# A change to a kernel

A Trainium2 kernel in raw Bass. Each change is traced through the code before it is run; then its result is given, and at the end why.

## The inputs

From the reference program:

~~~python
D_MODEL = 1024
BATCH = 1
SEQ = 256
DEPTH = 1
CHUNK = 64
SB_HEAD_DIM = 64
SB_HEADS = 4
SB_WIDTH = SB_HEADS * SB_HEAD_DIM
Q_BLOCK = 128
SUB = 32
POOL_WINDOWS = (2, 4, 8, 16)
POOL_GROUPS = len(POOL_WINDOWS)
POOL_WIDTH = D_MODEL - SB_WIDTH
POOL_GROUP_DIM = POOL_WIDTH // POOL_GROUPS
N_BRANCHES = 2
IN_WIDTH = 3 * SB_WIDTH + POOL_WIDTH + N_BRANCHES * D_MODEL
N_EXPERTS = 32
TOP_K = 4
D_EXPERT = D_MODEL
SWIGLU_LIMIT = 7.0
SWIGLU_ALPHA = 1.702
EXPERT_BLOCK = 256
NORM_EPS = 1e-6
kernel_name = "hybrid_stickbreak_pool_moe_encoder"
_drawn_inputs = setup_inputs
def setup_inputs(seed: int = 0) -> dict:
    key = jax.random.key(seed)
    ks = jax.random.split(key, 24)
    L, D = DEPTH, D_MODEL
    def nrm(k, shape, scale):
        return jax.random.normal(k, shape, jnp.float32) * scale
    return {
        "x": nrm(ks[0], (BATCH, SEQ, D), 1.0),
        "c": nrm(ks[1], (BATCH, D), 1.0),
        "ada_w": nrm(ks[2], (L, D, 6 * D), 0.5 * D ** -0.5),
        "ada_b": nrm(ks[3], (L, 6 * D), 0.01),
        "pre1_g": 1.0 + nrm(ks[4], (L, D), 0.05),
        "post1_g": 1.0 + nrm(ks[5], (L, D), 0.05),
        "pre2_g": 1.0 + nrm(ks[6], (L, D), 0.05),
        "post2_g": 1.0 + nrm(ks[7], (L, D), 0.05),
        "w_in": nrm(ks[8], (L, D, IN_WIDTH), D ** -0.5),
        "pool_w": nrm(ks[9], (L, POOL_GROUPS, POOL_GROUP_DIM, POOL_GROUP_DIM), POOL_GROUP_DIM ** -0.5),
        "pool_b": nrm(ks[10], (L, POOL_GROUPS, POOL_GROUP_DIM), 0.01),
        "pool_scale": 1.0 + nrm(ks[11], (L, POOL_GROUPS, POOL_GROUP_DIM), 0.1),
        "w_br_attn": nrm(ks[12], (L, SB_WIDTH, D), SB_WIDTH ** -0.5),
        "w_br_pool": nrm(ks[13], (L, POOL_WIDTH, D), POOL_WIDTH ** -0.5),
        "w_out": nrm(ks[14], (L, D, D), D ** -0.5),
        "router_w": nrm(ks[15], (L, D, N_EXPERTS), D ** -0.5),
        "router_b": nrm(ks[16], (L, N_EXPERTS), 0.01),
        "w_gu": nrm(ks[17], (L, N_EXPERTS, D, 2 * D_EXPERT), D ** -0.5),
        "b_gu": nrm(ks[18], (L, N_EXPERTS, 2 * D_EXPERT), 0.01),
        "w_dn": nrm(ks[19], (L, N_EXPERTS, D_EXPERT, D), D_EXPERT ** -0.5),
        "b_dn": nrm(ks[20], (L, N_EXPERTS, D), 0.01),
    }
def setup_inputs(seed=0):
    import zlib
    import numpy as np
    out = dict(_drawn_inputs(seed))
    spreads = {}
    factors = {'post2_g': 4.141, 'pool_b': 2.732, 'b_gu': 8.0, 'b_dn': 8.0}
    for name, (base, spread) in spreads.items():
        noise = np.random.default_rng([zlib.crc32(name.encode()), seed]).standard_normal(out[name].shape)
        drawn = base * np.exp(spread * noise) if base else spread * noise
        out[name] = __import__('jax').numpy.asarray(drawn.astype(out[name].dtype))
    for name, factor in factors.items():
        out[name] = (out[name] * factor).astype(out[name].dtype)
    return out
~~~

## The kernel

This version passes the check below. Parts that the changes do not touch are left out, as marked.

~~~python
# ... lines 1 to 6 stand in the diff
DB = D // P
BANK = 512
HEADS, HD = 4, 64
ATTN_W = HEADS * HD
POOL_W = D - ATTN_W
WINDOWS = (2, 4, 8, 16)
GROUP = POOL_W // len(WINDOWS)
PB = POOL_W // P
IN_W = 3 * ATTN_W + POOL_W + 2 * D
EXPERTS, TOP_K = 32, 4
F = D
CAP = 64
CHUNKS = SEQ // CAP
MAX_CHUNKS = EXPERTS + SEQ * TOP_K // CAP
# ... lines 21 to 32 stand in the diff
for _name, _count in (("ada_b", 6 * DB), ("pre1_g", DB), ("post1_g", DB), ("pre2_g", DB),
                      ("post2_g", DB), ("c", DB), ("pool_b", PB), ("pool_scale", PB)):
# ... lines 35 to 52 stand in the diff
          w_br_attn, w_br_pool, w_out, router_w, router_b, w_gu, b_gu, w_dn, b_dn, consts, out):
    f32, i32, u32, f32r = mybir.dt.float32, mybir.dt.int32, mybir.dt.uint32, mybir.dt.float32r
# ... lines 55 to 58 left out
    with ctx:
        def sb(name, shape, dt=f32):
            return ctx.enter_context(nc.sbuf_tensor(name, shape, dt))
        def sem(name):
            return ctx.enter_context(nc.semaphore(name))
        ring = sb("ring", [P, RING, SLOT_W])
        with nc.sbuf_tensor("act_hi", [P, DB, SEQ], f32r) as act_hi, \
                nc.sbuf_tensor("act_lo", [P, DB, SEQ], f32r) as act_lo, \
                nc.sbuf_tensor("w_hi", [P, PAIRS, PART_W], f32r) as w_hi, \
# ... lines 68 to 74 stand in the diff
        hT = sb("hT", [P, DB, SEQ])
        vu = sb("vu", [P, TT, D])
# ... lines 77 to 85 stand in the diff
        rw_sb = sb("rw_sb", [P, DB, EXPERTS])
        rb_sb = sb("rb_sb", [1, EXPERTS])
        modrow = sb("modrow", [P, BANK])
        mod = sb("mod", [P, 6 * DB])
        fac = sb("fac", [P, 4, DB])
        csig = sb("csig", [P, DB])
        cact = sb("cact", [P, DB, 32])
        stat = sb("stat", [P, 16])
# ... lines 94 to 100 left out
        logit0 = sb("logit0", [P, EXPERTS])
# ... lines 102 to 113 stand in the diff
            return cols[:, lo + a:(lo + b if b is not None else hi)]
        ident, ones = k("ident"), k("ones")
        band0 = k("band0").rearrange("p (g t) -> p g t", t=SEQ)
# ... lines 117 to 128 stand in the diff
        diag = area2[:, 0:1024].rearrange("p (b n) -> p b n", n=P)
        junk = area2[:, 3072:4096]
# ... lines 131 to 138 left out
        g_min, g_sig = area[:, 1408:1920], area[:, 1920:2432]
        u_clip, g_act, act_sb = area[:, 2432:2944], area[:, 2944:3456], area[:, 3456:3968]
# ... lines 141 to 146 stand in the diff
        const_in, rows_in, x_in, poolw_in, router_in, bias_in = map(
# ... lines 148 to 153 stand in the diff
        names = ("rows_turned", "cols_ready", "csig_ready", "cact_ready", "squares_ready", "var_ready",
                 "std_ready", "rstd_ready", "xhat_ready", "x_turned", "modrow_ready",
# ... lines 156 to 159 left out
                 "diag_ready", "spread_done", "spread_ready", "x1_ready",
                 "xn2_ready", "x2_turned", "h2_ready", "logit_done", "logit_ready", "exp_ready",
# ... lines 162 to 168 stand in the diff
                 "pick_turned", "pickT_ready", "scattered", "acc_ready")
        m = {n: sem(n) for n in names}
        block = ctx.enter_context(nc.Block())
        def slot_of(u):
            return ring[:, u % RING, :]
        def part_of(p):
# ... lines 175 to 200 stand in the diff
            if t == 0:
                engine.wait_ge(s["in_done"], n)
            else:
                used(engine, "w_in", 2 * n + 1)
        def branch_done(engine, semaphore, name, i, t, h):
            if (t, h) != (1, 1):
                engine.wait_ge(semaphore, 2 * t + h + 1)
# ... lines 208 to 210 left out
        def _(sp):
            sp.dma_start(const[:, 0:CONST_FIRST], consts[:, 0:CONST_FIRST]).then_inc(const_in, 16)
            sp.dma_start(x_sb[:, :, :], x[0].rearrange("(t p) n -> p t n", p=P)).then_inc(x_in, 16)
            sp.wait_ge(rows_in, 16 * len(ROWS))
            ada_v = ada_w[0].rearrange("(k p) n -> p k n", p=P)
            win_v = w_in[0].rearrange("(k p) n -> p k n", p=P)
            for u, (name, i) in enumerate(MIX_UNITS):
# ... lines 218 to 225 left out
                else:
                    w = {"br_attn": w_br_attn, "br_pool": w_br_pool, "w_out": w_out}[name]
                    dst = dst.rearrange("p (k n) -> p k n", n=D)
# ... lines 229 to 253 stand in the diff
            sp.wait_ge(x_in, 16 * (1 + TT))
        @block.tensor
        def _(pe):
            mm = nc.tensor.matmul
            def arrived(u):
                pe.wait_ge(unit_in[u % RING], 16 * (u // RING + 1))
# ... lines 260 to 264 left out
            def project_split(name, i, bank, n_k):
                for half, whi, wlo in parts_of(name, i):
                    kk = 2 * i + half
                    for t in range(TT):
                        at = slice(t * P, (t + 1) * P)
                        for h in range(2):
                            o, ws = ps[:, bank + 2 * t + h, :], slice(h * BANK, (h + 1) * BANK)
                            mm(o, act_hi[:, kk, at], whi[:, ws], start=(kk == 0), stop=False)
                            mm(o, act_hi[:, kk, at], wlo[:, ws], start=False, stop=False)
                            last = mm(o, act_lo[:, kk, at], whi[:, ws], start=False, stop=(kk == n_k - 1))
# ... lines 275 to 288 stand in the diff
                for i in range(4):
                    last = mm(view[:, i, :], modrow[:, i * P:(i + 1) * P], k("quad"), start=True, stop=True)
                last.then_inc(s["modcol_done"], 1)
# ... lines 292 to 296 left out
            pe.wait_ge(const_in, 16)
# ... lines 298 to 300 left out
            for t in range(TT):
                pe.wait_ge(s["xhat_ready"], t + 1)
                for b in range(DB):
# ... lines 304 to 310 stand in the diff
                for q, whi, wlo in parts_of("w_in", half):
                    pe.wait_ge(act_lo_ready, 2 * half + q + 1)
                    for k2 in range(2):
                        kk = 4 * half + 2 * q + k2
# ... lines 315 to 322 left out
            def in_block(n):
                for half in range(2):
                    for q, whi, wlo in parts_of("w_in", 2 * n + half):
                        for t in range(TT):
                            at = slice(t * P, (t + 1) * P)
                            o = ps[:, 2 * ((n - 1) % 2) + t, :]
                            for k2 in range(2):
                                kk = 4 * half + 2 * q + k2
# ... lines 331 to 350 left out
            pe.wait_ge(s["vu_ready"], 2)
# ... lines 352 to 358 stand in the diff
                mm(ps[:, 4 + par, :].rearrange("p (b q) -> p b q", b=2)[:, :, P:SEQ], k("ones_neg"), sp1[:, par],
# ... lines 360 to 393 left out
            for g in (0, 2, 1, 3):
                if g == 1:
                    pe.wait_ge(s["even_done"], 1)
                for ob, olo, ohi in parts(g):
                    d0 = ob * P + olo - g * GROUP
                    ins = parts(g)
                    for n, (ib, ilo, ihi) in enumerate(ins):
                        last = mm(ps[olo:ohi, 5 + ob // 2, (ob % 2) * SEQ:(ob % 2 + 1) * SEQ],
                                  poolw_sb[ilo:ihi, ib, d0:d0 + ohi - olo], mixT[ilo:ihi, ib, :],
                                  start=(n == 0), stop=(n == len(ins) - 1))
# ... lines 404 to 411 stand in the diff
                for h in range(2):
# ... lines 413 to 417 left out
            last.then_inc(unit_used, 1)
            pe.wait_ge(act_lo_ready, 5)
# ... lines 420 to 446 stand in the diff
                    last = nc.tensor.transpose(xT_ps[:, b, t * P:(t + 1) * P], x_sb[:, t, b * P:(b + 1) * P], ident)
# ... lines 448 to 492 left out
            def scatter(g):
                ge(pe, m["ye_ready"], g)
                ge(pe, m["pickT_ready"], g)
                for t in range(TT):
                    for h in range(2):
# ... lines 498 to 504 stand in the diff
                    last = nc.tensor.transpose(ps[:, TURN, j * P:(j + 1) * P], act_sb[:, j * P:(j + 1) * P], ident)
                    if release and j == 0:
# ... lines 507 to 513 stand in the diff
                        pe.wait_ge(unit_in[at], count)
                    w = slot_at(at).rearrange("p (k n) -> p k n", n=D)
                    lhs = actT[:, fb % 4, (fb // 4) * CAP:(fb // 4 + 1) * CAP]
                    for h in range(2):
                        last = mm(ps[CAP * h:CAP * h + CAP, DOWN, :], lhs, w[:, fb % 2, h * BANK:(h + 1) * BANK],
                                  start=(fb == 0), stop=(fb == DB - 1))
# ... lines 520 to 526 stand in the diff
                    pe.wait_ge(bias_in, 32)
                for n, (o, c0) in enumerate(outs):
                    last = mm(o, esel[:, :], bgu_sb[:, c0:c0 + BANK], start=True, stop=False)
# ... lines 530 to 536 stand in the diff
                        if release and kk and n == 0:
                            last.then_inc(unit_used, 1)
                    if kk == 1:
                        if not first:
# ... lines 541 to 573 stand in the diff
            A = nc.scalar.activation
            steps = [0]
            def link(ins):
                steps[0] += 1
                ins.then_inc(s["act_step"], 1)
                act.wait_ge(s["act_step"], steps[0])
# ... lines 580 to 588 left out
            def load_table(func):
# ... lines 590 to 597 stand in the diff
                act.dma_start(bgu_sb[:, :], b_gu[0]).then_inc(bias_in, 16)
                act.dma_start(bdn_sb[:, :], b_dn[0]).then_inc(bias_in, 16)
            def square_sums(src, at, done):
                for t in range(TT):
                    link(A(junk, src[:, t, :], ACT.Square, accum_out=stat[:, at + t:at + t + 1]))
                nc.scalar.activation(stat[:, 12:13], stat[:, at:at + 1], ACT.Copy).then_inc(s[done], 1)
            def std(n, at):
                act.wait_ge(s["var_ready"], n)
                A(stat[:, at:at + TT], stat[:, at:at + TT], ACT.Sqrt).then_inc(s["std_ready"], 1)
            def normed(n, at, src, dst, done):
                act.wait_ge(s["rstd_ready"], n)
                for t in range(TT):
                    A(dst[:, t, :], src[:, t, :], ACT.Copy, scale=stat[:, at + t:at + t + 1]).then_inc(s[done], 1)
            act.wait_ge(const_in, 16)
# ... lines 612 to 617 left out
            A(csig[:, :], col("c"), ACT.Sigmoid).then_inc(s["csig_ready"], 1)
            def split_hi(*which):
                for p in which:
                    u, raw = part_of(p)
                    if p % 2 == 0:
                        act.wait_ge(unit_in[u % RING], 16 * (u // RING + 1))
                    ge(act, pair_used, p - PAIRS + 1)
                    A(w_hi[:, p % PAIRS, :], raw, ACT.Copy).then_inc(hi_ready, 1)
            act.wait_ge(s["x_turned"], 1)
            act.wait_ge(s["mod_ready"], 1)
            for b in range(4, DB):
                last = A(hT[:, b, :], xT_ps[:, b, :], ACT.Identity, scale=fac[:, 0, b:b + 1], bias=mod[:, b:b + 1])
            link(last)
            for c2 in range(4):
                if c2 < 2:
                    act.wait_ge(s["h_low_ready"], c2 + 1)
# ... lines 634 to 640 stand in the diff
                    act.wait_ge(s["q_done"], 1)
                else:
# ... lines 643 to 648 stand in the diff
            act.wait_ge(s["z_done"], 1)
            A(e0v, z0, ACT.Abs).then_inc(s["act_step"], 1)
            A(e1v, z1, ACT.Abs).then_inc(s["act_step"], 1)
# ... lines 652 to 656 left out
            A(stat[:, 13:14], stat[:, 0:1], ACT.Copy).then_inc(s["sp_part"], 1)
# ... lines 658 to 668 left out
            A(a0, z0.rearrange("p a (b q) -> p a b q", b=2), ACT.Exp).then_inc(s["a_ready"], 1)
            A(a1, z1.rearrange("p a (b q) -> p a b q", b=2), ACT.Exp).then_inc(s["a_ready"], 1)
            split_hi(23, 24, 25)
# ... lines 672 to 678 stand in the diff
            split_hi(30)
# ... lines 680 to 685 stand in the diff
                    .then_inc(act_hi_ready, 1)
# ... lines 687 to 690 left out
            A(junk, y_ps[:, 0, :], ACT.Square, accum_out=stat[:, 2:3]).then_inc(s["y0_squared"], 1)
            act.wait_ge(s["y1_spread"], 1)
            act.wait_ge(s["y0_squared"], 1)
# ... lines 694 to 701 stand in the diff
            A(stat[:, 12:13], stat[:, 4:5], ACT.Copy).then_inc(s["squares_ready"], 1)
            std(3, 4)
            act.wait_ge(s["x2_turned"], 1)
            A(hT[:, 4:8, :], xT_ps[:, 4:8, :], ACT.Copy).then_inc(s["h2_ready"], 1)
# ... lines 706 to 710 left out
            A(top_e[:, :, :], top_f[:, :, :], ACT.Exp).then_inc(s["exp_ready"], 1)
            load_table(ACT.Sigmoid)
            def back(g, end=False):
                act.wait_ge(m["gmin_ready"], g)
                A(g_sig, g_min, ACT.Sigmoid, scale=ALPHA).then_inc(m["sig_ready"], 1)
# ... lines 716 to 725 left out
            def more_chunks(e):
                b0 = act.value_load(base[0:1, bass.ds(e, 1)], min_val=0, max_val=MAX_CHUNKS)
# ... lines 728 to 739 left out
            with act.Fori(1, EXPERTS) as e:
                b0 = act.value_load(base[0:1, bass.ds(e, 1)], min_val=1, max_val=MAX_CHUNKS)
# ... lines 742 to 746 left out
            for t in range(TT):
                act.wait_ge(s["ysum_ready"], t + 1)
                link(A(junk, yacc[:, t, :], ACT.Square, accum_out=stat[:, 6 + t:7 + t]))
            A(stat[:, 12:13], stat[:, 6:7], ACT.Copy).then_inc(s["squares_ready"], 1)
            std(4, 6)
        @block.gpsimd
        def _(pool):
# ... lines 754 to 765 stand in the diff
            steps = [0]
            def link(ins):
                steps[0] += 1
                ins.then_inc(s["dve_step"], 1)
                dve.wait_ge(s["dve_step"], steps[0])
# ... lines 771 to 774 left out
            def rstd(n, at, done=True):
                dve.wait_ge(s["std_ready"], n)
                ins = V.reciprocal(stat[:, at:at + TT], stat[:, at:at + TT])
                if done:
                    ins.then_inc(s["rstd_ready"], 1)
                else:
                    link(ins)
            def over(ap, n):
                return ap.unsqueeze(2).broadcast_to([ap.shape[0], ap.shape[1], n])
# ... lines 784 to 788 left out
            dve.wait_ge(s["cols_ready"], 1)
# ... lines 790 to 796 stand in the diff
                link(V.tensor_tensor(mod[:, 16 * j:16 * j + 16], ps[:, bank, 0:16], col("ada_b", 16 * j, 16 * j + 16),
                                     ALU.add))
            def factor(f, at, gain, plus):
                return V.scalar_tensor_tensor(out=fac[:, f, :], in0=mod[:, at:at + DB], scalar=plus, in1=col(gain),
                                              op0=ALU.add, op1=ALU.mult)
            def split_lo(*which):
                for p in which:
                    dve.wait_ge(hi_ready, p + 1)
                    V.tensor_tensor(w_lo[:, p % PAIRS, :], part_of(p)[1], w_hi[:, p % PAIRS, :].bitcast(f32),
                                    ALU.subtract).then_inc(lo_ready, 1)
            def act_lo_from(n, src, a, b):
                dve.wait_ge(act_hi_ready, n)
                V.tensor_tensor(act_lo[:, a:b, :], src, act_hi[:, a:b, :].bitcast(f32), ALU.subtract)\
                    .then_inc(act_lo_ready, 1)
# ... lines 811 to 813 left out
            V.tensor_copy(stat[:, 14:15], stat[:, 0:1]).then_inc(s["mod_ready"], 1)
# ... lines 815 to 843 left out
            V.tensor_copy(mixT, ps[:, 5:8, :].rearrange("p k (b t) -> p (k b) t", t=SEQ)).then_inc(s["mixT_ready"], 1)
            split_lo(*range(27, 31))
            dve.wait_ge(s["pool_done"], 1)
            for b in range(PB):
                last = V.tensor_scalar(poolT[:, b, :], ps[:, 5 + b // 2, (b % 2) * SEQ:(b % 2 + 1) * SEQ],
# ... lines 849 to 854 stand in the diff
                for h in range(2):
                    branch_done(dve, s["brA_done"], "br_attn", 0, t, h)
                    V.tensor_tensor(merged[:, t, h * BANK:(h + 1) * BANK], ps[:, 2 * t + h, :],
                                    gates[:, t, h * BANK:(h + 1) * BANK], ALU.mult).then_inc(s["brA_ready"], 1)
            split_lo(32, 33)
            for t in range(TT):
                for h in range(2):
                    branch_done(dve, s["brP_done"], "br_pool", 2, t, h)
                    link(V.tensor_tensor(prod[:, h, :], ps[:, 4 + 2 * t + h, :],
# ... lines 864 to 877 stand in the diff
            def spread_read(n, bank):
# ... lines 879 to 890 stand in the diff
            V.tensor_tensor(yspread[:, 1, :], y_ps[:, 1, :], spread[:, :], ALU.mult).then_inc(s["y1_spread"], 1)
# ... lines 892 to 895 left out
            dve.wait_ge(s["y1_spread"], 1)
# ... lines 897 to 911 stand in the diff
                V.scalar_tensor_tensor(out=logit[:, t, :], in0=ps[:, 5, t * EXPERTS:(t + 1) * EXPERTS],
                                       scalar=stat[:, 4 + t:5 + t], in1=logit0[:, :], op0=ALU.mult, op1=ALU.add)\
                    .then_inc(s["logits_here"], 1)
            for t in range(TT):
                dve.wait_ge(s["logits_here"], t + 1)
                V.max(top_v[:, t, :], logit[:, t, :]).then_inc(s["max_here"], 1)
            for t in range(TT):
                dve.wait_ge(s["max_here"], t + 1)
# ... lines 920 to 923 left out
                last = V.tensor_tensor(hot[:, t], k("expert").unsqueeze(1).broadcast_to([P, TOP_K, EXPERTS]),
                                       over(top_g[:, t, :], EXPERTS), ALU.is_equal)
# ... lines 926 to 994 left out
            def more_chunks(e):
                b0 = dve.value_load(base[0:1, bass.ds(e, 1)], min_val=0, max_val=MAX_CHUNKS)
# ... lines 997 to 1006 left out
            with dve.Fori(1, EXPERTS) as e:
                b0 = dve.value_load(base[0:1, bass.ds(e, 1)], min_val=1, max_val=MAX_CHUNKS)
# ... lines 1009 to 1073 left out
~~~

## The check

Each version is built for the chip and then run in the instruction-level simulator with its race detector on. The run must end, and the outputs must be finite and agree with the reference within bounds. A version can fail by a data race, a semaphore race, a deadlock, NaN or inf, wrong values, a read of memory that it has not written, or a refusal by the build. The simulator fills memory that was never written with NaN and refuses most reads of bytes that still belong to an earlier tile.

## Change 1, to the kernel above

~~~diff
--- before.py
+++ after.py
@@ -1,6 +1,7 @@
 import concourse.bass as bass
 from concourse import mybir
 from contextlib import ExitStack
+import math
 P = 128
 SEQ, D = 256, 1024
 TT = SEQ // P
@@ -21,12 +22,13 @@
 LIMIT, ALPHA, EPS = 7.0, 1.702, 1e-6
 CONSTS = {}
 _at = 0
-for _name, _width in (("ident", P), ("ones", P), ("quad", 4), ("tri_neg", P), ("ones_neg", P), ("before", P),
-                      ("band0", len(WINDOWS) * SEQ), ("band1", len(WINDOWS) * P),
+for _name, _width in (("ident", P), ("ones", P), ("quad", 4), ("tri_neg", P), ("ones_neg", P),
+                      ("band0", len(WINDOWS) * SEQ), ("band1", len(WINDOWS) * P), ("before", P),
                       ("slot", CHUNKS * P), ("expert", EXPERTS), ("before_e", EXPERTS + 1), ("passed", CHUNKS - 1)):
     CONSTS[_name] = (_at, _at + _width)
     _at += _width
 CONST_W = _at
+N_BANDS = CONSTS["band1"][1] - CONSTS["tri_neg"][0]
 CONST_FIRST = CONSTS["quad"][1]
 ROWS = {}
 _at = 0
@@ -35,18 +37,27 @@
     ROWS[_name] = (_at, _at + _count)
     _at += _count
 N_ROWS = _at
-RING, LATE, SLOT_W = 7, 5, 2048
-SLOTS = RING + LATE
-MIX_UNITS = ([("ada0", k) for k in range(DB)] + [("w_in", i) for i in range(2 * IN_W // BANK)]
-             + [("br_attn", 0)] + [("br_pool", i) for i in range(3)]
-             + [("ada1", k) for k in range(DB)] + [("ada2", k) for k in range(DB // 2)]
-             + [("w_out", i) for i in range(4)] + [("ada2", k) for k in range(DB // 2, DB)])
+RING, LATE, EXTRA, SLOT_W = 7, 5, 4, 2048
+SLOTS = RING + LATE + EXTRA
+POOL_ADA = [(f"ada{j}", k) for j in (1, 2) for k in range(DB)]
+MIX_UNITS = [("ada0", k) for k in range(DB)] + [("w_in", i) for i in range(2)]
+_weights = ([("w_in", i) for i in range(2, 2 * IN_W // BANK)] + [("br_attn", 0)]
+            + [("br_pool", i) for i in range(3)] + [("w_out", i) for i in range(4)])
+for _i, _unit in enumerate(_weights):
+    MIX_UNITS += [_unit] + POOL_ADA[_i:_i + 1]
 N_MIX = len(MIX_UNITS)
 GU_UNITS, DN_UNITS = DB, 4
-assert GU_UNITS + DN_UNITS == SLOTS
+UNITS = GU_UNITS + DN_UNITS
+assert UNITS == RING + LATE
+ROUND = SLOTS // math.gcd(UNITS, SLOTS)
+TURNS = UNITS // math.gcd(UNITS, SLOTS)
+assert EXPERTS % ROUND == 0
 SPLIT_UNITS = [u for u, (name, _) in enumerate(MIX_UNITS) if name in ("w_in", "br_pool", "w_out")]
 PARTS, PART_W, PAIRS = 2 * len(SPLIT_UNITS), SLOT_W // 2, 3
-N_DIRECT = N_MIX - len(SPLIT_UNITS)
+POOL_UNITS = [MIX_UNITS.index(unit) for unit in POOL_ADA]
+DIRECT_UNITS = [u for u in range(N_MIX) if u not in SPLIT_UNITS + POOL_UNITS]
+N_DIRECT = len(DIRECT_UNITS)
+BEFORE_MASKS = (5, 9)
 def unit_of(name, i):
     return MIX_UNITS.index((name, i))
 def build(nc, x, c, ada_w, ada_b, pre1_g, post1_g, pre2_g, post2_g, w_in, pool_w, pool_b, pool_scale,
@@ -68,7 +79,7 @@
                 nc.sbuf_tensor("w_lo", [P, PAIRS, PART_W], f32r) as w_lo:
             pass
         late = sb("late", [P, LATE, SLOT_W])
-        const = sb("const", [P, CONST_W])
+        const = sb("const", [P, CONST_W + SLOT_W - N_BANDS])
         rows = sb("rows", [N_ROWS, P])
         cols = sb("cols", [P, N_ROWS])
         x_sb = sb("x_sb", [P, TT, D])
@@ -77,9 +88,7 @@
         merged = sb("merged", [P, TT, D])
         area = sb("area", [P, 4096])
         area2 = sb("area2", [P, 3 * 1536])
-        qkT = sb("qkT", [P, 4, SEQ])
-        attnT = sb("attnT", [P, 2, SEQ])
-        poolw_sb = sb("poolw_sb", [P, PB, GROUP])
+        area3 = sb("area3", [P, 6 * SEQ + PB * GROUP])
         spread = sb("spread", [P, D])
         bgu_sb = sb("bgu_sb", [EXPERTS, 2 * F])
         bdn_sb = sb("bdn_sb", [EXPERTS, D])
@@ -102,12 +111,13 @@
         mask = sb("mask", [P, TT, EXPERTS])
         gate = sb("gate", [P, TT, EXPERTS])
         rank = sb("rank", [P, TT, EXPERTS])
-        gateT = sb("gateT", [EXPERTS, SEQ])
         nchunk = sb("nchunk", [EXPERTS, 4])
         base = sb("base", [1, 3 * EXPERTS + 1], i32)
-        esel = sb("esel", [EXPERTS, CAP])
+        bands_end = CONSTS["band1"][1]
         def k(name):
             a, b = CONSTS[name]
+            if a >= bands_end:
+                a, b = a + SLOT_W - N_BANDS, b + SLOT_W - N_BANDS
             return const[:, a:b]
         def col(name, a=0, b=None):
             lo, hi = ROWS[name]
@@ -117,12 +127,19 @@
         band1 = k("band1").rearrange("p (g t) -> p g t", t=P)
         slot = k("slot").rearrange("p (c s) -> p c s", s=P)
         gates = area[:, :].rearrange("p (t n) -> p t n", t=TT)
+        qkT = area3[:, 0:4 * SEQ].rearrange("p (b t) -> p b t", t=SEQ)
+        attnT = area3[:, 4 * SEQ:6 * SEQ].rearrange("p (b t) -> p b t", t=SEQ)
+        poolw_sb = area3[:, 6 * SEQ:].rearrange("p (b d) -> p b d", d=GROUP)
+        bands_at = CONSTS["tri_neg"][0]
+        extra = [area2[:, 1024:3072], area3[:, 0:SLOT_W], const[:, bands_at:bands_at + SLOT_W],
+                 vu.rearrange("p t n -> p (t n)")]
         xhat = merged
         sp0 = area2[:, 0:1024].rearrange("p (a b q) -> p a b q", a=2, b=2)
         sp1 = area2[:, 1024:1536].rearrange("p (a b q) -> p a b q", a=2, b=2)
         e0, e1 = area2[:, 1536:2560], area2[:, 2560:3072]
         a0 = area2[:, 3072:4096].rearrange("p (a b q) -> p a b q", a=2, b=2)
         a1 = area2[:, 4096:4608].rearrange("p (a b q) -> p a b q", a=2, b=2)
+        ada_sum = [None, merged.rearrange("p t n -> p (t n)"), hT.rearrange("p b t -> p (b t)")]
         mixT = area2[:, 0:1536].rearrange("p (b t) -> p b t", t=SEQ)
         poolT = area2[:, 1536:3072].rearrange("p (b t) -> p b t", t=SEQ)
         prod = area2[:, 3072:3072 + 1024].rearrange("p (a n) -> p a n", a=2)
@@ -141,6 +158,8 @@
         actT = area2[:, 3072:3584].rearrange("p (j s) -> p j s", s=P)
         ye = area2[:, 3584:4096]
         pickT = area2[:, 4096:4352]
+        gateT = area2[0:EXPERTS, 4352:4608]
+        esel = area[0:EXPERTS, 3968:3968 + CAP]
         ps = ctx.enter_context(nc.psum_tensor("ps", [P, 8, BANK], f32))
         xT_ps = ps[:, 0:4, :].rearrange("p k (b t) -> p (k b) t", t=SEQ)
         GATE, UP, GATHER, DOWN, TURN = range(5)
@@ -148,6 +167,7 @@
             sem, ("const_in", "rows_in", "x_in", "poolw_in", "router_in", "bias_in"))
         unit_in = [sem(f"unit_in{i}") for i in range(SLOTS)]
         unit_used = sem("unit_used")
+        ada_weighed = sem("ada_weighed")
         hi_ready, lo_ready = sem("hi_ready"), sem("lo_ready")
         pair_used = sem("pair_used")
         act_hi_ready, act_lo_ready = sem("act_hi_ready"), sem("act_lo_ready")
@@ -162,7 +182,7 @@
                  "mask_ready", "gate_ready", "rank_done", "count_done", "nchunk_ready", "base_done",
                  "base_ready", "gateT_done", "gateT_ready", "bias_done", "dve_step",
                  "act_step", "out_done", "rank_ready", "y0_squared", "y1_spread", "shift_ready", "logit0_done",
-                 "logit0_ready", "logits_here", "max_here", "ysum_ready")
+                 "logit0_ready", "logits_here", "ada_done", "max_here", "ysum_ready")
         s = {n: sem(n) for n in names}
         names = ("pick_ready", "gathered", "xgm_ready", "xg_ready", "gu_done", "gmin_ready", "sig_ready",
                  "u_ready", "gact_ready", "act_ready", "turned", "actT_ready", "down_done", "ye_ready",
@@ -175,26 +195,28 @@
             u = SPLIT_UNITS[p // 2]
             return u, ring[:, u % RING, (p % 2) * PART_W:(p % 2 + 1) * PART_W]
         def slot_at(at):
-            return ring[:, at, :] if at < RING else late[:, at - RING, :]
-        def expert_slot(j):
-            return (N_MIX + j) % RING if j < RING else j
+            return ring[:, at, :] if at < RING else late[:, at - RING, :] if at < UNITS else extra[at - UNITS]
+        def place(q):
+            return ((N_MIX + q) % RING, (N_MIX + q) // RING) if q < RING else (q, 0)
+        def expert_units(first, count, rnd, r):
+            for j in range(first, first + count):
+                at, in_mixer = place((UNITS * r + j) % SLOTS)
+                yield at, 16 * (in_mixer + (UNITS * r + j) // SLOTS + 1) + 16 * TURNS * rnd
         def ge(engine, semaphore, value):
             if isinstance(value, int) and value <= 0:
                 return
             engine.wait_ge(semaphore, value)
-        def expert_units(first, count, e):
-            for j in range(first, first + count):
-                before = (N_MIX + j) // RING if j < RING else 0
-                yield expert_slot(j), 16 * (before + 1) + 16 * e
         def used(engine, name, i):
             u = unit_of(name, i)
             if u in SPLIT_UNITS:
                 engine.wait_ge(pair_used, 2 * SPLIT_UNITS.index(u) + 2)
             else:
-                engine.wait_ge(unit_used, u + 1 - sum(v < u for v in SPLIT_UNITS))
+                engine.wait_ge(unit_used, DIRECT_UNITS.index(u) + 1)
         def released(engine, u):
             if u in SPLIT_UNITS:
                 engine.wait_ge(lo_ready, 2 * SPLIT_UNITS.index(u) + 2)
+            elif u in POOL_UNITS:
+                engine.wait_ge(ada_weighed, POOL_UNITS.index(u) + 1)
             elif u >= 0:
                 used(engine, *MIX_UNITS[u])
         def in_block_done(engine, n, t):
@@ -229,25 +251,37 @@
                     src = w[0].rearrange("(k p) n -> p k n", p=P)[:, 2 * i:2 * i + 2, :]
                 released(sp, u - RING)
                 sp.dma_start(dst, src).then_inc(unit_in[u % RING], 16)
-            def expert(e, used_before):
-                for j in range(SLOTS):
-                    at = expert_slot(j)
+            def expert(rnd, r, used_before):
+                e = ROUND * rnd + r
+                for j in range(UNITS):
+                    at = place((UNITS * r + j) % SLOTS)[0]
                     if j < GU_UNITS:
                         dst, src = slot_at(at), w_gu[0, e, j * P:(j + 1) * P, :]
                     else:
                         i = j - GU_UNITS
                         dst = slot_at(at).rearrange("p (k n) -> p k n", n=D)
                         src = w_dn[0, e, 2 * i * P:2 * (i + 1) * P, :].rearrange("(k p) n -> p k n", p=P)
-                    used_before(j)
+                    used_before(UNITS * e + j)
                     sp.dma_start(dst, src).then_inc(unit_in[at], 16)
-            def used_in_mixer(j):
-                if j < RING:
-                    released(sp, N_MIX + j - RING)
-                else:
+            def free_at_first(n):
+                if n < RING:
+                    released(sp, N_MIX + n - RING)
+                elif n == RING:
                     sp.wait_ge(pair_used, PARTS)
-            expert(0, used_in_mixer)
-            with sp.Fori(1, EXPERTS) as e:
-                expert(e, lambda j: sp.wait_ge(unit_used, N_DIRECT + SLOTS * (e - 1) + j + 1))
+                elif n == UNITS:
+                    sp.wait_ge(act_lo_ready, 5)
+                    used(sp, "br_attn", 0)
+                elif n == SLOTS - 1:
+                    sp.wait_ge(s["x1_ready"], TT)
+                elif n >= SLOTS:
+                    free_again(n)
+            def free_again(n):
+                sp.wait_ge(unit_used, N_DIRECT + 1 - SLOTS + n)
+            for r in range(ROUND):
+                expert(0, r, free_at_first)
+            with sp.Fori(1, EXPERTS // ROUND) as rnd:
+                for r in range(ROUND):
+                    expert(rnd, r, free_again)
             for t in range(TT):
                 sp.wait_ge(s["out_done"], t + 1)
                 sp.dma_start(out[0, t * P:(t + 1) * P, :], tail[:, t, :]).then_inc(x_in, 16)
@@ -275,14 +309,20 @@
                             if kk == n_k - 1 and (t, h) != (1, 1) and name == "br_pool":
                                 last.then_inc(s["brP_done"], 1)
                     last.then_inc(pair_used, 1)
-            def ada_rows(j, bank, k0, k1):
-                for kk in range(k0, k1):
+            def ada_rows(j, bank):
+                for kk in range(DB):
                     u = unit_of(f"ada{j}", kk)
                     arrived(u)
                     for q in range(4):
                         last = mm(ps[32 * q:32 * q + 32, bank, :], cact[:, kk, :],
                                   slot_of(u)[:, q * BANK:(q + 1) * BANK], start=(kk == 0), stop=(kk == DB - 1))
                     last.then_inc(unit_used, 1)
+            def ada_summed(j, bank):
+                pe.wait_ge(ada_weighed, j * DB)
+                for q in range(4):
+                    last = mm(ps[32 * q:32 * q + 32, bank, :], ones[:, 0:32],
+                              ada_sum[j][:, q * BANK:(q + 1) * BANK], start=True, stop=True)
+                last.then_inc(s["ada_done"], 1)
             def ada_cols(j, bank):
                 pe.wait_ge(s["modrow_ready"], j + 1)
                 view = ps[:, bank, 0:16].rearrange("p (q i) -> p i q", i=4)
@@ -304,7 +344,7 @@
                     last = nc.tensor.transpose(xT_ps[:, b, t * P:(t + 1) * P], xhat[:, t, b * P:(b + 1) * P], ident)
             last.then_inc(s["x_turned"], 1)
             pe.wait_ge(s["cact_ready"], 1)
-            ada_rows(0, 4, 0, DB)
+            ada_rows(0, 4)
             pe.wait_ge(s["cols_ready"], 1)
             ada_cols(0, 5)
             for half in range(2):
@@ -352,7 +392,7 @@
             in_block(3)
             pe.wait_ge(s["vu_ready"], 4)
             in_block(4)
-            pe.wait_ge(const_in, 32)
+            pe.wait_ge(const_in, 48)
             pe.wait_ge(s["sp_masked"], 2)
             for par in range(2):
                 mm(ps[:, 4 + par, :], k("tri_neg"), sp0[:, par], start=True, stop=True)
@@ -404,8 +444,9 @@
                 if g == 2:
                     last.then_inc(s["even_done"], 1)
             last.then_inc(s["pool_done"], 1)
+            pe.wait_ge(s["attnT_ready"], 1)
+            ada_summed(1, 4)
             pe.wait_ge(s["gates_ready"], 8)
-            pe.wait_ge(s["attnT_ready"], 1)
             arrived(unit_of("br_attn", 0))
             w = slot_of(unit_of("br_attn", 0)).rearrange("p (k n) -> p k n", n=D)
             for t in range(TT):
@@ -420,27 +461,30 @@
             for i in range(3):
                 project_split("br_pool", i, 4, PB)
             pe.wait_ge(s["brA_ready"], 4)
-            ada_rows(1, 0, 0, DB)
-            pe.wait_ge(s["brP_ready"], 4)
+            ada_cols(1, 0)
+            ada_summed(2, 1)
             mT_ps = ps[:, 4:8, :].rearrange("p k (b t) -> p (k b) t", t=SEQ)
-            for b in range(DB):
-                for t in range(TT):
+            for t in range(TT):
+                pe.wait_ge(s["brP_ready"], 4)
+                for b in range(DB):
                     last = nc.tensor.transpose(mT_ps[:, b, t * P:(t + 1) * P], merged[:, t, b * P:(b + 1) * P], ident)
             last.then_inc(s["m_turned"], 1)
+            pe.wait_ge(s["mod_ready"], 2)
+            pe.wait_ge(s["modrow_ready"], 3)
+            pe.wait_ge(act_lo_ready, 6)
+            project_split("w_out", 0, 0, DB)
             pe.wait_ge(act_lo_ready, 9)
-            ada_cols(1, 4)
+            project_split("w_out", 1, 0, DB)
             spread_over(1, 6)
-            ada_rows(2, 5, 0, DB // 2)
+            ada_cols(2, 5)
+            project_split("w_out", 2, 0, DB)
             pe.wait_ge(s["shift_ready"], 1)
             pe.wait_ge(router_in, 32)
             for kk in range(DB):
                 mm(ps[:, 4, 0:EXPERTS], diag[:, kk, :], rw_sb[:, kk, :], start=(kk == 0), stop=False)
             mm(ps[:, 4, 0:EXPERTS], ones[0:1, :], rb_sb[0:1, :], start=False, stop=True)\
                 .then_inc(s["logit0_done"], 1)
-            for i in range(4):
-                project_split("w_out", i, 0, DB)
-            ada_rows(2, 5, DB // 2, DB)
-            ada_cols(2, 4)
+            project_split("w_out", 3, 0, DB)
             for t in range(TT):
                 pe.wait_ge(s["x1_ready"], t + 1)
                 for b in range(DB):
@@ -498,7 +542,7 @@
                         last = mm(ps[:, TURN + 2 * t + h, :], pickT[CAP * h:CAP * h + CAP, t * P:(t + 1) * P],
                                   ye[CAP * h:CAP * h + CAP, :], start=True, stop=True)
                 last.then_inc(m["scattered"], 1)
-            def down(g, e, release):
+            def down(g, rnd, r, release):
                 pe.wait_ge(m["act_ready"], g)
                 pe.wait_ge(m["acc_ready"], g)
                 for j in range(4):
@@ -507,7 +551,7 @@
                         last.then_inc(unit_used, 1)
                 last.then_inc(m["turned"], 1)
                 pe.wait_ge(m["actT_ready"], g)
-                arrivals = list(expert_units(GU_UNITS, DN_UNITS, e))
+                arrivals = list(expert_units(GU_UNITS, DN_UNITS, rnd, r))
                 for fb in range(DB):
                     at, count = arrivals[fb // 2]
                     if fb % 2 == 0:
@@ -520,7 +564,7 @@
                         if release and fb and fb % 2 == 0 and h == 0:
                             last.then_inc(unit_used, 1)
                 last.then_inc(m["down_done"], 1)
-            def gate_up(g, e, release, release_before, first=False):
+            def gate_up(g, rnd, r, release, release_before, first=False):
                 outs = [(ps[CAP * h:CAP * h + CAP, bank, :], (2 * bank + h) * BANK)
                         for bank in (GATE, UP) for h in range(2)]
                 if first:
@@ -530,7 +574,7 @@
                     if release_before and n == 0:
                         last.then_inc(unit_used, 1)
                 pe.wait_ge(m["xg_ready"], g + 1)
-                for kk, (at, count) in enumerate(expert_units(0, GU_UNITS, e)):
+                for kk, (at, count) in enumerate(expert_units(0, GU_UNITS, rnd, r)):
                     pe.wait_ge(unit_in[at], count)
                     for n, (o, c0) in enumerate(outs):
                         last = mm(o, xg[:, kk, :], slot_at(at)[:, c0:c0 + BANK], start=False, stop=(kk == DB - 1))
@@ -541,33 +585,41 @@
                             scatter(g)
                         turn_pick(g)
                 last.then_inc(m["gu_done"], 1)
-            def chunk(g, e, e_before, last, last_before):
+            def chunk(g, of, of_before, last, last_before):
                 gather(g)
-                down(g, e_before, last_before)
-                gate_up(g, e, last, last_before)
+                down(g, *of_before, last_before)
+                gate_up(g, *of, last, last_before)
             def first_chunk(last):
                 gather(0)
-                gate_up(0, 0, last, False, first=True)
+                gate_up(0, 0, 0, last, False, first=True)
                 output_bias()
-            def expert(e, start):
+            def expert(rnd, r):
+                e, of, of_before = ROUND * rnd + r, (rnd, r), (rnd, r - 1) if r else (rnd - 1, ROUND - 1)
+                def start(b0, last):
+                    if isinstance(e, int) and e == 0:
+                        first_chunk(last)
+                    else:
+                        chunk(b0, of, of_before, last, True)
                 n = pe.value_load(base[0:1, bass.ds(e + EXPERTS + 1, 1)], min_val=1, max_val=CHUNKS)
                 b0 = pe.value_load(base[0:1, bass.ds(e, 1)], min_val=0, max_val=MAX_CHUNKS)
                 with pe.If(n > 1):
                     start(b0, False)
                     with pe.If(n > 2):
                         with pe.Fori(1, n - 1) as c:
-                            chunk(b0 + c, e, e, False, False)
+                            chunk(b0 + c, of, of, False, False)
                     final = pe.value_load(base[0:1, bass.ds(e + 2 * EXPERTS + 1, 1)], min_val=1,
                                           max_val=MAX_CHUNKS)
-                    chunk(final, e, e, True, False)
+                    chunk(final, of, of, True, False)
                 with pe.Else():
                     start(b0, True)
             pe.wait_ge(s["base_ready"], 2)
-            expert(0, lambda b0, last: first_chunk(last))
-            with pe.Fori(1, EXPERTS) as e:
-                expert(e, lambda b0, last: chunk(b0, e, e - 1, last, True))
+            for r in range(ROUND):
+                expert(0, r)
+            with pe.Fori(1, EXPERTS // ROUND) as rnd:
+                for r in range(ROUND):
+                    expert(rnd, r)
             n = pe.value_load(base[0:1, EXPERTS:EXPERTS + 1], min_val=EXPERTS, max_val=MAX_CHUNKS)
-            down(n, EXPERTS - 1, False)
+            down(n, EXPERTS // ROUND - 1, ROUND - 1, False)
             scatter(n)
         @block.scalar
         def _(act):
@@ -590,8 +642,9 @@
                 tables[0] += 1
                 A(unread[:, tables[0]:tables[0] + 1], ident[:, 0:1], func)
             def small_loads():
-                act.dma_start(const[:, CONST_FIRST:CONST_W], consts[:, CONST_FIRST:CONST_W]).then_inc(const_in, 16)
-                act.dma_start(poolw_sb[:, :, :], pool_w[0].rearrange("g n d -> (g n) d")
+                act.dma_start(const[:, CONST_FIRST:bands_end], consts[:, CONST_FIRST:bands_end]).then_inc(const_in, 16)
+                act.dma_start(const[:, bands_end + SLOT_W - N_BANDS:], consts[:, bands_end:]).then_inc(const_in, 16)
+                act.dma_start(poolw_sb, pool_w[0].rearrange("g n d -> (g n) d")
                               .rearrange("(b p) d -> p b d", p=P)).then_inc(poolw_in, 16)
                 act.dma_start(rw_sb[:, :, :], router_w[0].rearrange("(k p) e -> p k e", p=P)).then_inc(router_in, 16)
                 act.dma_start(rb_sb[:, :], router_b).then_inc(router_in, 16)
@@ -634,7 +687,6 @@
                 A(act_hi[:, 2 * c2:2 * c2 + 2, :], hT[:, 2 * c2:2 * c2 + 2, :], ACT.Copy).then_inc(act_hi_ready, 1)
                 if c2 == 0:
                     split_hi(0)
-            small_loads()
             split_hi(1, 2, 3, 4, 5)
             for n, scale in ((0, HD ** -0.5), (1, 1.0)):
                 if n == 0:
@@ -643,6 +695,7 @@
                     used(act, "w_in", 1)
                 A(qkT[:, 2 * n:2 * n + 2, :], ps[:, 4 + 2 * n:6 + 2 * n, 0:SEQ], ACT.Copy, scale=scale)\
                     .then_inc(s["qk_ready"], 1)
+            small_loads()
             split_hi(*range(6, 14))
             z0, z1 = ps[:, 4:6, :], ps[:, 6:8, 0:SEQ]
             e0v, e1v = e0.rearrange("p (a n) -> p a n", a=2), e1.rearrange("p (a n) -> p a n", a=2)
@@ -672,7 +725,7 @@
             gate_block(5)
             split_hi(26)
             act.wait_ge(s["o_done"], 1)
-            A(attnT[:, :, :], ps[:, 4, :].rearrange("p (b t) -> p b t", t=SEQ), ACT.Copy)\
+            A(attnT, ps[:, 4, :].rearrange("p (b t) -> p b t", t=SEQ), ACT.Copy)\
                 .then_inc(s["attnT_ready"], 1)
             split_hi(27, 28, 29)
             gate_block(6)
@@ -680,6 +733,8 @@
             act.wait_ge(s["poolT_ready"], 1)
             A(act_hi[:, 0:PB, :], poolT, ACT.Copy).then_inc(act_hi_ready, 1)
             split_hi(*range(31, 37))
+            act.wait_ge(s["ada_done"], 2)
+            A(modrow[:, :], ps[:, 1, :], ACT.Copy).then_inc(s["modrow_ready"], 1)
             act.wait_ge(s["m_turned"], 1)
             for n in range(4):
                 A(act_hi[:, 2 * n:2 * n + 2, :], ps[:, 4 + n, :].rearrange("p (b t) -> p b t", t=SEQ), ACT.Copy)\
@@ -694,8 +749,6 @@
             link(A(junk, y_ps[:, 1, :], ACT.Square, accum_out=stat[:, 3:4]))
             A(stat[:, 12:13], stat[:, 2:3], ACT.Copy).then_inc(s["squares_ready"], 1)
             std(2, 2)
-            used(act, "ada2", DB - 1)
-            A(modrow[:, :], ps[:, 5, :], ACT.Copy).then_inc(s["modrow_ready"], 1)
             for t in range(TT):
                 act.wait_ge(s["x1_ready"], t + 1)
                 link(A(junk, x_sb[:, t, :], ACT.Square, accum_out=stat[:, 4 + t:5 + t]))
@@ -754,12 +807,31 @@
             def causal(tile, width, done):
                 nc.gpsimd.affine_select(out=tile, in_=tile, compare_op=ALU.is_gt, fill=0.0, base=0,
                                         pattern=[[0, 2], [0, 2], [1, width]], channel_multiplier=-1).then_inc(done, 1)
+            def weigh(units):
+                for n in units:
+                    name, kk = POOL_ADA[n]
+                    u, total = POOL_UNITS[n], ada_sum[int(name[3])]
+                    pool.wait_ge(unit_in[u % RING], 16 * (u // RING + 1))
+                    if kk == 0:
+                        ins = nc.gpsimd.tensor_scalar(total, slot_of(u), cact[:, kk, 0:1], None, ALU.mult)
+                    else:
+                        pool.wait_ge(ada_weighed, n)
+                        ins = nc.gpsimd.scalar_tensor_tensor(out=total, in0=slot_of(u), scalar=cact[:, kk, 0:1],
+                                                             in1=total, op0=ALU.mult, op1=ALU.add)
+                    ins.then_inc(ada_weighed, 1)
+            pool.wait_ge(s["cact_ready"], 1)
+            pool.wait_ge(s["x_turned"], 1)
+            weigh(range(0, BEFORE_MASKS[0]))
             pool.wait_ge(s["sp_ready"], 2)
             causal(sp0, SEQ, s["sp_masked"])
             causal(sp1, P, s["sp_masked"])
+            weigh(range(BEFORE_MASKS[0], DB))
+            pool.wait_ge(act_lo_ready, 4)
+            weigh(range(DB, BEFORE_MASKS[1]))
             pool.wait_ge(s["a_ready"], 2)
             causal(a0, SEQ, s["a_masked"])
             causal(a1, P, s["a_masked"])
+            weigh(range(BEFORE_MASKS[1], 2 * DB))
         @block.vector
         def _(dve):
             V = nc.vector
@@ -790,7 +862,10 @@
             V.tensor_tensor(cact[:, :, :], over(col("c"), 32), over(csig[:, :], 32), ALU.mult)\
                 .then_inc(s["cact_ready"], 1)
             def mod_rows(j, bank):
-                used(dve, f"ada{j}", DB - 1)
+                if j == 0:
+                    used(dve, "ada0", DB - 1)
+                else:
+                    dve.wait_ge(s["ada_done"], 1)
                 V.tensor_copy(modrow[:, :], ps[:, bank, :]).then_inc(s["modrow_ready"], 1)
             def mod_cols(j, bank):
                 dve.wait_ge(s["modcol_done"], j + 1)
@@ -849,6 +924,7 @@
                                        col("pool_b", b, b + 1), col("pool_scale", b, b + 1), ALU.add, ALU.mult)
             last.then_inc(s["poolT_ready"], 1)
             dve.wait_ge(s["poolT_ready"], 1)
+            mod_rows(1, 4)
             act_lo_from(5, poolT, 0, PB)
             split_lo(31)
             for t in range(TT):
@@ -864,14 +940,6 @@
                                          gates[:, t, D + h * BANK:D + (h + 1) * BANK], ALU.mult))
                     half = merged[:, t, h * BANK:(h + 1) * BANK]
                     V.tensor_tensor(half, half, prod[:, h, :], ALU.add).then_inc(s["brP_ready"], 1)
-            mod_rows(1, 0)
-            split_lo(34, 35, 36)
-            dve.wait_ge(s["m_turned"], 1)
-            for n in range(4):
-                act_lo_from(6 + n, ps[:, 4 + n, :].rearrange("p (b t) -> p b t", t=SEQ), 2 * n, 2 * n + 2)
-            mod_cols(1, 4)
-            link(factor(1, 2 * DB, "post1_g", 0.0))
-            V.tensor_copy(stat[:, 14:15], stat[:, 0:1]).then_inc(s["mod_ready"], 1)
             def diagonal(f):
                 V.tensor_tensor(diag, ident.unsqueeze(1).broadcast_to([P, DB, P]), over(fac[:, f, :], P), ALU.mult)\
                     .then_inc(s["diag_ready"], 1)
@@ -879,12 +947,28 @@
                 dve.wait_ge(s["spread_done"], n)
                 ins = V.tensor_copy(spread[:, :].rearrange("p (h n) -> p h n", h=2), ps[:, bank:bank + 2, :])
                 ins.then_inc(s["spread_ready"], 1)
+            split_lo(34, 35, 36)
+            mod_cols(1, 0)
+            factor(1, 2 * DB, "post1_g", 0.0).then_inc(s["mod_ready"], 1)
+            dve.wait_ge(s["m_turned"], 1)
+            for n in range(4):
+                act_lo_from(6 + n, ps[:, 4 + n, :].rearrange("p (b t) -> p b t", t=SEQ), 2 * n, 2 * n + 2)
+            split_lo(37)
+            dve.wait_ge(s["mod_ready"], 2)
             diagonal(1)
+            split_lo(38)
             spread_read(1, 6)
+            split_lo(39)
             V.tensor_copy(diag, over(mod[:, 3 * DB:4 * DB], P)).then_inc(s["shift_ready"], 1)
+            mod_cols(2, 5)
+            link(factor(2, 4 * DB, "pre2_g", 1.0))
+            link(factor(3, 5 * DB, "post2_g", 0.0))
+            split_lo(40)
             dve.wait_ge(s["logit0_done"], 1)
             V.tensor_copy(logit0[:, :], ps[:, 4, 0:EXPERTS]).then_inc(s["logit0_ready"], 1)
-            split_lo(*range(37, PARTS))
+            split_lo(41)
+            dve.wait_ge(s["logit0_ready"], 1)
+            link(V.tensor_tensor(rw_sb[:, :, :], rw_sb[:, :, :], over(fac[:, 2, :], EXPERTS), ALU.mult))
             y_ps = ps[:, 0:4, :].rearrange("p (t h) n -> p t (h n)", t=TT)
             dve.wait_ge(s["spread_ready"], 1)
             used(dve, "w_out", 3)
@@ -897,15 +981,10 @@
             for t in range(TT):
                 V.scalar_tensor_tensor(out=x_sb[:, t, :], in0=yspread[:, t, :], scalar=stat[:, 2 + t:3 + t],
                                        in1=x_sb[:, t, :], op0=ALU.mult, op1=ALU.add).then_inc(s["x1_ready"], 1)
-            mod_cols(2, 4)
-            link(factor(2, 4 * DB, "pre2_g", 1.0))
-            dve.wait_ge(s["logit0_ready"], 1)
-            link(V.tensor_tensor(rw_sb[:, :, :], rw_sb[:, :, :], over(fac[:, 2, :], EXPERTS), ALU.mult))
             variance(3, 4)
             dve.wait_ge(s["x2_turned"], 1)
             V.tensor_copy(hT[:, 0:4, :], xT_ps[:, 0:4, :]).then_inc(s["h2_ready"], 1)
             rstd(3, 4, done=False)
-            link(factor(3, 5 * DB, "post2_g", 0.0))
             diagonal(3)
             dve.wait_ge(s["logit_done"], 1)
             for t in range(TT):
~~~

### Trace

1. Hunks, in order.
- Constants: `before` moves behind `band1`; `N_BANDS` is new.
- Units: `EXTRA` = 4, `SLOTS` = 16; `MIX_UNITS` interleaves ada1/ada2 with weights; `ROUND`, `TURNS`, `POOL_UNITS`, `DIRECT_UNITS` are new.
- SBUF: `const` is padded; `area3` replaces `qkT`, `attnT`, `poolw_sb`; `gateT` and `esel` become views; `extra` lists four slots; `ada_sum` reuses `merged` and `hT`.
- Semaphores: `ada_weighed`, `ada_done`, four more `unit_in`.
- Helpers: `place`, `expert_units`, `used`, `released`.
- SP: experts in rounds of four.
- PE: `ada_summed` replaces `ada_rows` for j = 1, 2; `w_out` is interleaved; expert loop in rounds.
- ACT: `small_loads` later and split; the third `modrow` copy is earlier.
- Pool: `weigh` accumulates the ada products.
- DVE: the modulation work is reordered.

2. Space. `area3` is 6*256 + 6*192 = 2688 columns, the sum of the three old tensors. `const` grows by 2048 − 1792 = 256 columns (1 KiB); `gateT` (1 KiB) and `esel` (256 B) go. The net falls.

3. Constants. `tri_neg`, `ones_neg`, `band0`, `band1` make 128+128+1024+512 = 1792. `k` shifts names at or past `bands_end` by 256, and the third DMA fills exactly `const[:, bands_end + 256:]`. Three DMAs give `const_in` 48, and PE waits 48. ACT issues the later two after its own `const_in` 16, so the first threshold cannot be met by them. The host array's order is not printed; it follows `CONSTS` if built from it.

4. Unit layout. ada0 is 0–7, w_in 0 and 1 are 8 and 9, weight i sits at 10+2i, pool unit n at 11+2n, w_out at 42–45; `N_MIX` = 46. w_in i is 6+2i for i ≥ 2, br_attn is 34, br_pool 36, 38, 40. `DIRECT_UNITS` is ada0 plus br_attn, 9; PE increments `unit_used` 8+1 times. Counts agree.

5. Can Pool's mask waits deadlock the ring? Pool weighs n = 0–4 (units 11–19), then waits `sp_ready`. SP loads u after u−7 is released, so everything through 27 can load. PE before `sp_masked` runs `in_block(4)`, w_in 8 and 9, units 22 and 24, which need 15 and 17 released: n = 2 and 3. Unit 28 needs n = 5. Next, n = 5–8 (units 21–27) go before `a_ready`; unit 27 needs unit 20, w_in 7, used in `in_block(3)`. Loads then reach 35, covering w_in 13 at 32. The exact place of ACT's splits for parts 20–22 is left out; PE's printed order does not need them before `sp_masked`. Then n = 9–15: unit 41 needs br_attn, which PE reaches after `ada_summed(1, 4)`, needing only 8 weighings. br_pool 0, 1 and 2 need n = 9, 10 and 11. No cycle appears.

6. Pool buffers. `merged` held xhat; Pool waits `x_turned`, after PE's reads. `hT` is overwritten after `act_lo_ready` 4, and each low split waited on `act_hi_ready`, so both readers are done. `pool.wait_ge(ada_weighed, n)` orders each read of `total` behind the previous write, which also meets the Trainium skill's GPSIMD warning that consecutive Pool instructions are no barrier between cores. Each lane stays in its own partition, and all operands are SBUF fp32. The Trainium skill does not say whether the fused form is refused on Pool; that remains a small build risk. The numerical form is sound: ones-column sums over partitions of sum_k w*c equal the old matmul.

7. PSUM of the ada sums. Bank 4: PE waits `attnT_ready`, so ACT has read it; DVE copies after `ada_done` 1; br_pool rewrites it after `act_lo_ready` 5, which DVE issues after that copy on its FIFO queue. Bank 0: `ada_cols(1, 0)` follows `brA_ready` 4; DVE reads it, and `mod_ready` 2 precedes `w_out` 0. Bank 1: `ada_summed(2, 1)`, ACT copies it, and `modrow_ready` 3 precedes `w_out` 0. Bank 5: written after `act_lo_ready` 9, when the transposes have been read. All four close.

8. `modrow`. DVE's second write follows `modcol_done` 1 from `mod_cols(0)`; ACT's third follows `ada_done` 2, which PE issues after `ada_cols(1)`. `mod_ready` now rides on `factor` itself; `mod_cols` is linked before it. `merged` is rewritten by brA after `brA_done`, later on PE than `ada_summed(1)`.

9. Does the interleaved `w_out` deadlock? Parts 34–41, three pairs; hi of p needs `pair_used` p−2. DVE: lo 34–36, low activations 6–9, lo 37 (needs part 34 used; PE can, with `act_lo_ready` 6 and `mod_ready` 2). Then `diagonal(1)`, lo 38 (part 35). `spread_read` needs PE past `w_out` 1, parts 36 and 37, both available. Lo 39, shift copy after `spread_done`, `mod_cols(2, 5)`, lo 40 (part 37 used). `logit0_done` follows `w_out` 2 with parts 38 and 39, ready; then lo 41. The chain advances. ACT's hi splits for 37 on are in omitted lines. `rw_sb` is scaled after `logit0_ready`, so PE's first read is over, and before DVE's `h2_ready`.

10. Expert slots. gcd(12, 16) = 4, `ROUND` 4, `TURNS` 3. place(0) = (4, 6): units 4, 11, …, 39 are six loads. place(3) = (0, 7): seven loads, 0 … 42. For e = 1, j = 4, q wraps to 0 and awaits 16*(6+1+1) = 128, the second expert load there. Round 1 adds 48. e = 31 is round 7, r = 3, inside the Fori's limit. Reuse: load n waits 9+1−16+n; n = 16 gives 10, one expert unit released. `of_before` for r = 0 is (rnd−1, 3), right.

11. Extra slots' first loads. n = 12 waits `act_lo_ready` 5 and br_attn: poolT's two readers are done, mixT earlier; `diag` stops at 1024, `junk` starts at 3072. n = 13: `qkT`, `attnT`, 512 columns of `poolw_sb`, covered by br_attn's use and pool's completion. n = 14: the bands were read before mixT. n = 15: `vu` waits `x1_ready` 2. Aliases in omitted lines 131–138 cannot be checked; `x1_ready` covers a reader such as yspread.

12. `esel` is at area 3968–4032, just past `act_sb`; `gateT` at area2 4352–4608, past `pickT`. The old contents, gates and a1, are dead in the expert phase. Their writers are left out.

13. Weighing. No printed line breaks. The riskiest new access is Pool's writing over `hT` and `merged`; `pool.wait_ge(act_lo_ready, 4)` and `pool.wait_ge(s["x_turned"], 1)` close it. Residual risks are hidden aliases of `vu`, register use of the unrolled PE experts, and Pool's fused instruction. The forecast is a pass.

Verdict before the run: it passes the check (chance of passing: 75 in 100).

### Result

The version was refused by the build.

~~~text
ValueError: I-5558: Engine Pool is invalid for TensorScalarPtr instruction. Must be DVE. A scalar_tensor_tensor runs only on the Vector engine (DVE), and the compiler refuses the program. Use nc.vector.scalar_tensor_tensor
  line 1150, in kernel: build(nc, *args)
  line 805, in build: @block.gpsimd
  line 824, in _: weigh(range(0, BEFORE_MASKS[0]))
  line 819, in weigh: ins = nc.gpsimd.scalar_tensor_tensor(out=total, in0=slot_of(u), scalar=cact[:, kk, 0:1],
~~~

## Trying a fix

The build refuses `nc.gpsimd.scalar_tensor_tensor` in `weigh`: line 824 calls `weigh(range(0, BEFORE_MASKS[0]))` and line 819 is the fused instruction, which exists only on DVE. Step 6 left this open as a small build risk. For n = 0, `kk == 0` takes the plain `tensor_scalar`, which is built; n = 1 is the first to reach the `else` branch that the change added. A repair can form product and sum on Pool in two instructions, with somewhere to keep the product and a wait or an explicit drain between them. The ring slot can hold it: only Pool reads a pool unit, and SP reloads the slot after `ada_weighed`. Moving the work to DVE would break the change's plan and its queue order. No other printed Pool instruction is fused.

~~~diff
--- before.py
+++ after.py
@@ -168,5 +168,5 @@
         unit_in = [sem(f"unit_in{i}") for i in range(SLOTS)]
         unit_used = sem("unit_used")
-        ada_weighed = sem("ada_weighed")
+        ada_weighed, ada_scaled = sem("ada_weighed"), sem("ada_scaled")
         hi_ready, lo_ready = sem("hi_ready"), sem("lo_ready")
         pair_used = sem("pair_used")
@@ -813,10 +813,12 @@
                     u, total = POOL_UNITS[n], ada_sum[int(name[3])]
                     pool.wait_ge(unit_in[u % RING], 16 * (u // RING + 1))
+                    ge(pool, ada_weighed, n)
                     if kk == 0:
                         ins = nc.gpsimd.tensor_scalar(total, slot_of(u), cact[:, kk, 0:1], None, ALU.mult)
                     else:
-                        pool.wait_ge(ada_weighed, n)
-                        ins = nc.gpsimd.scalar_tensor_tensor(out=total, in0=slot_of(u), scalar=cact[:, kk, 0:1],
-                                                             in1=total, op0=ALU.mult, op1=ALU.add)
+                        nc.gpsimd.tensor_scalar(slot_of(u), slot_of(u), cact[:, kk, 0:1], None, ALU.mult)\
+                            .then_inc(ada_scaled, 1)
+                        pool.wait_ge(ada_scaled, n - n // DB)
+                        ins = nc.gpsimd.tensor_tensor(total, total, slot_of(u), ALU.add)
                     ins.then_inc(ada_weighed, 1)
             pool.wait_ge(s["cact_ready"], 1)
~~~

Both instructions are ordinary Pool forms on SBUF fp32. `ada_scaled` counts one per unit with `kk` above 0, so n = 1 to 7 await 1 to 7 and n = 9 to 15 await 8 to 14. The add follows the product, and the slot is released only by the add's `ada_weighed`. No SBUF is added and one semaphore is. Any extra rounding is tiny. The refusal may have hidden faults in later code, chiefly the aliases and the unrolled expert loops; a pass is still more likely. Chance of passing: 66 in 100.

The patched version passed the check.

The run confirms that the split form builds on Pool and that the rest of the change passes; the patched version was not run on a chip. It cures the fault and gives up the fused single instruction. The forecast's "the slot is released only by the add's `ada_weighed`" is false for n = 0 and n = 8, whose multiply releases it. `ge(pool, ada_weighed, n)`, placed before every multiply, was not tested alone.

## Why change 1 failed

Which engine may issue an operation is a rule of its own, apart from where the operands lie and what type they have, and the message supplies it for this operation. No schedule and no data matter, since the build stops before any run. Before the change the Pool block's printed instructions were only the `affine_select` calls in `causal`, and `factor` issued the fused form through `V`, which is `nc.vector`.

On a chip. The build refuses this version, so no program exists and nothing reaches a chip.

The trace in hindsight. Step 6 reached the right instruction and did not settle it: it left "a small build risk", and step 13 listed it last. Step 13's "No printed line breaks" does not hold, because the refused line is printed in the diff. That all operands were SBUF fp32 was taken as nearly enough, but memory and dtype legality do not settle engine legality.

The printed code shows a contrast: the other printed `scalar_tensor_tensor` calls, as in `factor` and in the residual update of `x_sb`, are all `V.` calls, and `V = nc.vector`. Among the printed lines, the change is the first to issue that operation from `nc.gpsimd`. That contrast raised the risk without proving the rule.

Step 5 has a slip: it ties the release of unit 20 to its use in `in_block(3)`, but `released` waits on `lo_ready` for a split unit, so the low split on VectorE frees it. Recounted, the layout in step 4 (`N_MIX` = 46) and the slot counts in step 10 (128, and 48 per round) hold. The patched version keeps both, and its pass shows that the other risks which step 13 named do not fail the check.

To carry over. When a change moves arithmetic to GpSimd, check that each operation itself is allowed on that engine, apart from its operands' memory and dtype: the message restricts `scalar_tensor_tensor` to the Vector engine.
